# Two-stage transformer forward pass with attention mixers, experts and modulated norms

A Trainium2 kernel in Tile, and a series of changes to it. Each change is traced through the code, then its result is given.

`main` carries 256 tokens of width 1024 in the two SBUF tiles `self.x` through two layers of `mixer1` and a dense or eight-expert feed-forward, a final norm, and then two layers of three blocks whose norms use rows that `ada` computes in the background. Weights arrive by `nc.sync.dma_start` in `raw` tiles; `split` turns each into a high and a low `F32R` part, and `mm3` sums three matmuls per product in a PSUM tile. ScalarE and VectorE evacuate PSUM, and `resid` defers the residual addition to the next `norm` or to `final`. `moe` always runs `experts(0)` and runs `experts(1)` under `tc.If(n > P)` when an expert has more than 128 tokens. Each tag has a fixed number of slots, and the waits between engines are generated from the recorded reads and writes of every tile.

## The inputs

The reference program's inputs, by name, type and shape:

~~~text
x: float32 [1, 256, 1024]
norm_mix: float32 [2, 1024]
w_in: float32 [2, 1024, 2048]
w_pool: float32 [2, 4, 128, 128]
pool_scale: float32 [2, 512]
attn_gain: float32 [2, 512]
w_out: float32 [2, 1024, 1024]
norm_ffn: float32 [2, 1024]
ffn_wg: float32 [1, 1024, 2816]
ffn_wu: float32 [1, 1024, 2816]
ffn_wd: float32 [1, 2816, 1024]
w_router: float32 [1, 1024, 8]
moe_wg: float32 [1, 8, 1024, 3584]
moe_wu: float32 [1, 8, 1024, 3584]
moe_wd: float32 [1, 8, 3584, 1024]
final_norm: float32 [1024]
c_2: float32 [1, 1024]
w_ada_2: float32 [2, 1024, 9216]
b_ada_2: float32 [2, 9216]
norm_g_2: float32 [2, 3, 1024]
w_in_2: float32 [2, 1024, 3656]
qk_g_2: float32 [2, 4, 64]
out_g_2: float32 [2, 1024]
w_out_2: float32 [2, 1024, 1024]
ffn_w1_2: float32 [2, 2, 1024, 2816]
ffn_w3_2: float32 [2, 2, 1024, 2816]
ffn_w2_2: float32 [2, 2, 2816, 1024]
~~~

## The kernel

This version passes the check below. Parts that the changes do not touch are left out, as marked.

~~~python
import math
from contextlib import ExitStack
import numpy as np
import concourse.bass as bass
import concourse.bacc as _bacc
import concourse.mybir as mybir
from concourse.tile import TileContext
F32 = mybir.dt.float32
F32R = mybir.dt.float32r
I32 = mybir.dt.int32
AF = mybir.ActivationFunctionType
ALU = mybir.AluOpType
AX = mybir.AxisListType
P = 128
D = 1024
S = 256
KC = D // P
DH = 64
EPS = 1e-6
FF1 = 2816
FFE = 3584
NE = 8
NEG = -float(2.0 ** 100)
MARK = -3.0e38
STOP = None
SKIP = False
# ... lines 27 to 29 left out
FINE_R, FINE_1, FINE_2 = 2, 1, 1
ORDER1 = (("dn", "dn"), ("acc", "trp"), "UcdAV0hgzB1y23ba", (0, 4))
ORDER = "IKOrrAV0fB13WC2SDT"
def _consts():
# ... lines 34 to 60 left out
    ang = t.astype(np.float32)[:, None] * inv[None, :]
    cos, sin = np.cos(ang).astype(np.float32), np.sin(ang).astype(np.float32)
    rope = np.stack([np.concatenate([cos, cos], 1), np.concatenate([-sin, sin], 1)], 1)
    rope = np.ascontiguousarray(rope.reshape(2, P, 2, 16).transpose(1, 0, 2, 3))
    pri = np.tile((NE - np.arange(NE, dtype=np.float32))[None, None, :], (P, 2, 1))
    return {"k_pool": pool, "k_lnc": lnc, "k_tri": tri, "k_mk": mk, "k_rope": rope, "k_pri": pri}
class K:
    def __init__(self, ctx, tc, a, out):
        self.tc, self.nc, self.a, self.out = tc, tc.nc, a, out
        nc = self.nc
        sb = ctx.enter_context(tc.tile_pool(name="sb", bufs=1))
        ps = ctx.enter_context(tc.tile_pool(name="ps", bufs=1, space=bass.MemoryType.PSUM))
        self.sb, self.ps = sb, ps
        self.dr = ctx.enter_context(tc.tile_pool(name="dr", bufs=1, space=bass.MemoryType.DRAM))
        self.n = 0
        self.bg = []
        self.debt = 0.0
        self.resid = None
        self.fine = 1
        self.half = sb.tile([P, 1], F32, name="half")
        nc.vector.memset(self.half, -0.5)
        self.x = [sb.tile([P, D], F32, name=f"x{t}") for t in range(2)]
        for hf in range(2):
            s = slice(hf * 512, hf * 512 + 512)
            nc.sync.dma_start(self.x[0][:, s], a["x"][0, 0:P, s])
        self.A = self.bc_row(a["norm_mix"][0])
        tri = sb.tile([P, 4, P], F32, name="tri")
        nc.sync.dma_start(tri, a["k_tri"])
        self.ident, self.causal, self.negtri, self.negones = tri[:, 0], tri[:, 1], tri[:, 2], tri[:, 3]
        nc.sync.dma_start(self.x[1], a["x"][0, P:2 * P, :])
        self.tri = tri
    def consts(self):
        nc, sb, a = self.nc, self.sb, self.a
        mk = self.tp([P, 2, P])
        nc.sync.dma_start(mk, a["k_mk"][:, 0:2])
        rr = sb.tile([P, 4, P], F32R, name="rr")
        nc.scalar.activation(rr[:, 0:2], self.tri[:, 0:2], AF.Copy)
        nc.scalar.activation(rr[:, 2:4], mk, AF.Copy)
        self.identr, self.causalr, self.strictr, self.onesr = rr[:, 0], rr[:, 1], rr[:, 2], rr[:, 3]
        self.rope = sb.tile([P, 2, 2, 16], F32, name="rope")
        nc.sync.dma_start(self.rope, a["k_rope"])
        cc = sb.tile([P, KC], F32, name="cc")
        nc.sync.dma_start(cc, a["c_2"].rearrange("o (p k) -> p (o k)", p=P))
        self.sc = sb.tile([P, KC], F32, name="sc")
        nc.scalar.activation(self.sc, cc, AF.Silu)
    def nm(self, s):
        self.n += 1
        return f"{s}_{self.n}"
    def t(self, tag, shape, dt=F32, bufs=1):
        return self.sb.tile(shape, dt, name=self.nm(tag), tag=tag, bufs=bufs)
    def ts(self, shape=(P, 512), dt=F32):
        return self.t("ts", list(shape), dt, TS)
    def tp(self, shape=(P, 512), dt=F32):
        return self.t("tp", list(shape), dt, TP)
    def lt(self, shape=(P, 512), dt=F32):
        return self.t("lt", list(shape), dt, LT)
    def t1(self, shape=(P, 256), dt=F32):
        return self.t("t1", list(shape), dt, T1)
    def h4(self, shape=(P, D), dt=F32):
        return self.t("h4", list(shape), dt, H4)
    def hT(self):
        return self.t("hT", [P, KC, P], F32R, HT)
    def qk(self, shape=(P, 4, S)):
        return self.t("qk", list(shape), F32, QK)
    def row(self):
        return self.t("row", [P, D], F32, ROW)
    def sm(self, n):
        return self.t("sm", [P, n], F32, 16)
    def acc(self):
        return self.ps.tile([P, 512], F32, name=self.nm("acc"), tag="acc", bufs=2)
    def tra(self):
        return self.ps.tile([P, 512], F32, name=self.nm("tra"), tag="tra", bufs=1)
    def trp(self):
        return self.ps.tile([P, 512], F32, name=self.nm("trp"), tag="trp", bufs=1)
    def dn(self):
        return self.ps.tile([P, 512], F32, name=self.nm("dn"), tag="dn", bufs=4)
    def bc_to(self, dst, ap):
        self.nc.sync.dma_start(dst, bass.AP(tensor=ap.tensor, offset=ap.offset, ap=[[0, P], [1, dst.shape[1]]]))
    def bc_row(self, ap):
        r = self.row()
        self.bc_to(r, ap)
        return r
    def run_bg(self, n=1):
        self.debt += n
        n = int(self.debt)
        self.debt -= n
        while n > 0 and self.bg:
            try:
                next(self.bg[0])
                n -= 1
            except StopIteration:
                self.bg.pop(0)
    def drain_bg(self):
        self.debt = 0.0
        self.run_bg(10 ** 9)
        self.debt = 0.0
    def raw(self, shape):
        return self.t("raw", list(shape), F32, RAW)
    def split(self, src, shape):
        nc = self.nc
        hi = self.t("whi", list(shape), F32R, WB)
        lo = self.t("wlo", list(shape), F32R, WB)
        nc.scalar.activation(hi, src, AF.Copy)
        if len(shape) == 2:
            w = D // self.fine
            for c in range(0, D, w):
                nc.vector.tensor_tensor(lo[:, c:c + w], src[:, c:c + w], hi[:, c:c + w], op=ALU.subtract)
        elif self.fine == 1:
            nc.vector.tensor_tensor(lo, src, hi, op=ALU.subtract)
        else:
            w = 2 * shape[2] // self.fine
            for j in range(2):
                for c in range(0, shape[2], w):
                    nc.vector.tensor_tensor(lo[:, j, c:c + w], src[:, j, c:c + w], hi[:, j, c:c + w], op=ALU.subtract)
        return hi, lo
    def load_cols(self, pieces, n):
        nc = self.nc
        res = []
        for h in range(4):
            r = self.raw([P, 2, n])
            o = 0
            for ap in pieces:
                m = ap.shape[1]
                nc.sync.dma_start(r[:, :, o:o + m], ap[h * 256:(h + 1) * 256, :].rearrange("(k p) n -> p k n", p=P))
                o += m
            hi, lo = self.split(r, [P, 2, n])
            res += [(hi[:, 0], lo[:, 0]), (hi[:, 1], lo[:, 1])]
        return res
    def load_rows(self, ap, n):
        res = []
        for c in range(n):
            r = self.raw([P, D])
            self.nc.sync.dma_start(r, ap[c * P:(c + 1) * P, :])
            res.append(self.split(r, [P, D]))
        return res
    def mm3(self, out, l, r, first, last):
        nc = self.nc
        nc.tensor.matmul(out, l[0], r[0], start=first, stop=False)
        nc.tensor.matmul(out, l[0], r[1], start=False, stop=False)
        nc.tensor.matmul(out, l[1], r[0], start=False, stop=last)
    def rstd(self, ss, n):
        nc = self.nc
        ms = self.sm(1)
        if n == 2:
            nc.vector.tensor_scalar(ms, ss[:, 0:1], ss[:, 1:2], EPS, op0=ALU.add, op1=ALU.add)
        else:
            nc.vector.tensor_scalar(ms, ss, EPS, None, op0=ALU.add)
        r = self.sm(1)
        nc.gpsimd.tensor_tensor(r, ms, self.half, op=ALU.pow)
        return r
    def row_rstd(self, src, n, junk):
        w = min(n, 512)
        k = n // w
        ss = self.sm(k)
        for c in range(k):
            s = slice(c * w, (c + 1) * w)
            self.nc.scalar.activation(junk[:, s], src[:, s], AF.Square, scale=1.0 / math.sqrt(n),
                                      accum_out=ss[:, c:c + 1])
        return self.rstd(ss, k)
    def flush(self, tb):
        if self.resid:
            for hf in range(2):
                self.resid(tb, hf)
            if tb:
                self.resid = None
    def norm(self, tb, A, sh=None):
        nc = self.nc
        self.flush(tb)
        h = self.h4()
        rs = self.row_rstd(self.x[tb], D, h)
        for c in range(2):
            s = slice(c * 512, c * 512 + 512)
            nc.vector.scalar_tensor_tensor(h[:, s], self.x[tb][:, s], rs, A[:, s], op0=ALU.mult, op1=ALU.mult)
            if sh is not None:
                nc.vector.tensor_tensor(h[:, s], h[:, s], sh[:, s], op=ALU.add)
        return h
    def transpose_split(self, h, hi, lo, c0, n, tags):
        nc = self.nc
        for j in range(0, n, 4):
            m = min(4, n - j)
            p = tags[(j // 4) % len(tags)]()
            for c in range(m):
                nc.tensor.transpose(p[:, c * P:(c + 1) * P], h[:, (j + c) * P:(j + c + 1) * P], self.ident)
            pv = p[:, :m * P].rearrange("p (c t) -> p c t", t=P)
            d = slice(c0 + j, c0 + j + m)
            nc.scalar.activation(hi[:, d, :], pv, AF.Copy)
            nc.vector.tensor_tensor(lo[:, d, :], pv, hi[:, d, :], op=ALU.subtract)
    def norm_T(self, A, sh=None):
        hT = []
        for tb in range(2):
            h = self.norm(tb, A, sh)
            hi, lo = self.hT(), self.hT()
            self.transpose_split(h, hi, lo, 0, KC, (self.trp, self.tra))
            hT.append((hi, lo))
        return hT
    def proj(self, hT, w, n, evac):
        for tb in range(len(hT)):
            p = self.acc()
            hi, lo = hT[tb]
            for k in range(KC):
                self.mm3(p[:, :n], (hi[:, k], lo[:, k]), w[k], k == 0, k == KC - 1)
            evac(tb, p[:, :n])
    def rows_acc(self, dn, aT, w, first, last):
        n = len(w)
        for tb in range(len(dn)):
            pairs = [(c, hf) for hf in range(2) for c in range(n)] if last else \
                    [(c, hf) for c in range(n) for hf in range(2)]
            for c, hf in pairs:
                s = slice(hf * 512, hf * 512 + 512)
                self.mm3(dn[tb][hf], (aT[tb][0][:, c], aT[tb][1][:, c]), (w[c][0][:, s], w[c][1][:, s]),
                         first and c == 0, last and c == n - 1)
    def add_x(self, tb, hf, p, g=None, f=1.0):
        nc = self.nc
        s = slice(hf * 512, hf * 512 + 512)
        x = self.x[tb][:, s]
        if g is None:
            nc.vector.tensor_tensor(x, p, x, op=ALU.add)
        else:
            t = self.tp()
            nc.vector.scalar_tensor_tensor(t, p, f, g[:, s], op0=ALU.mult, op1=ALU.mult)
            nc.vector.tensor_tensor(x, t, x, op=ALU.add)
    def gated(self, hT, wg, wu, o, n, tb_done, bg=0):
        nc = self.nc
        w = self.load_cols([wg[:, o:o + n]], n)
        sg = []
        def silu(tb, p):
            s = self.tp()
            nc.scalar.activation(s[:, :n], p, AF.Silu)
            sg.append(s)
        self.proj(hT, w, n, silu)
        self.run_bg(bg)
        w = self.load_cols([wu[:, o:o + n]], n)
        def mult(tb, p):
            nc.vector.tensor_tensor(sg[tb][:, :n], p, sg[tb][:, :n], op=ALU.mult)
            tb_done(tb, sg[tb])
        self.proj(hT, w, n, mult)
        self.run_bg(bg)
    def swiglu(self, hT, wg, wu, wd, ff, dn, ntb, bg=0, hook=None, pend=None):
        r = ff % 512
        groups = ([(0, r)] if r else []) + [(o, 512) for o in range(r, ff, 512)]
        def down(item, last):
            aT, o, n, first = item
            w = self.load_rows(wd[o:o + n, :], n // P)
            self.rows_acc(dn, aT, w, first, last)
        for gi, (o, n) in enumerate(groups):
            if gi == 0 and pend is not None:
                continue
            aT = []
            def split(tb, s):
                ah = self.ts([P, 4, P], F32R)
                al = self.ts([P, 4, P], F32R)
                self.transpose_split(s, ah, al, 0, n // P, ((self.trp, self.tra)[tb],))
                aT.append((ah, al))
            self.gated(hT, wg, wu, o, n, split, bg)
            if hook is not None:
                hook(gi)
# ... lines 317 to 320 left out
        down(pend, True)
    def dense_ffn(self, A, sh, wg, wu, wd, g=None, f=1.0, bg=0):
        hT = self.norm_T(A, sh)
        dn = [[self.dn() for _ in range(2)] for _ in range(2)]
        self.swiglu(hT, wg, wu, wd, FF1, dn, 2, bg)
        self.drain_bg()
        g = g() if g else None
        self.resid = lambda tb, hf: self.add_x(tb, hf, dn[tb][hf], g, f)
    def transposes_to(self, src, dst, tb, scale=None):
        nc = self.nc
        n = dst.shape[1]
        p = self.trp()
        for c in range(n):
            nc.tensor.transpose(p[:, c * P:(c + 1) * P], src[:, c * P:(c + 1) * P], self.ident)
        pv = p[:, :n * P].rearrange("p (c t) -> p c t", t=P)
        nc.scalar.activation(dst[:, :, tb * P:(tb + 1) * P], pv, AF.Copy)
    def softmax_pv(self, tb, qT, kT, v, v0, bias, o, stag, ptag):
# ... lines 338 to 341 left out
        pv = ptag()
        den = self.sm(nh)
        order = list(range(0, nh, 2)) + list(range(1, nh, 2))
        per = min(per, nh // 2)
        for h0 in range(0, nh, per):
            hs = per
            sp = stag()
            for i in range(hs):
# ... lines 350 to 354 left out
                bias(c)
            nm = self.sm(hs)
            nc.vector.tensor_reduce(nm, sp[:, :hs * kw].rearrange("p (h k) -> p h k", k=kw), axis=AX.X,
                                    op=ALU.max, negate=True)
            pr = self.ts()
            for i in range(hs):
                c = slice(i * kw, (i + 1) * kw)
                nc.scalar.activation(pr[:, c], sp[:, c], AF.Exp, bias=nm[:, i:i + 1],
                                     accum_out=den[:, order[h0 + i]:order[h0 + i] + 1])
            nb = hs * (tb + 1)
            tp = self.tra()
            for b in range(nb):
                nc.tensor.transpose(tp[:, b * P:(b + 1) * P], pr[:, b * P:(b + 1) * P], self.ident)
            pT = self.ts()
            nc.vector.tensor_copy(pT[:, :nb * P], tp[:, :nb * P])
            for i in range(hs):
                h = order[h0 + i]
                for kb in range(tb + 1):
                    b = i * (tb + 1) + kb
                    nc.tensor.matmul(pv[:, h * DH:(h + 1) * DH], pT[:, b * P:(b + 1) * P],
                                     v[kb][:, v0 + h * DH:v0 + (h + 1) * DH], start=kb == 0, stop=kb == tb)
        rd = self.sm(nh)
        nc.vector.reciprocal(rd, den)
        nc.vector.tensor_tensor(o.rearrange("p (h d) -> p h d", d=DH),
                                pv[:, :nh * DH].rearrange("p (h d) -> p h d", d=DH),
                                rd[:, :, None].to_broadcast([P, nh, DH]), op=ALU.mult)
    def ev_pairs(self, dst):
        nc = self.nc
        def f(tb, p):
            t = self.tp()
            nc.scalar.activation(t[:, 0:256], p[:, 0:256], AF.Copy, scale=0.125)
            nc.scalar.activation(t[:, 256:512], p[:, 256:512], AF.Copy)
            self.transposes_to(t, dst, tb)
        return f
# ... lines 389 to 394 left out
        def bias_table():
            if l == 0:
                self.consts()
            lnf = self.tp([P, 384])
            nc.sync.dma_start(lnf, a["k_lnc"])
            nc.scalar.activation(lnh, lnf, AF.Copy)
            nc.vector.tensor_tensor(lnl, lnf, lnh, op=ALU.subtract)
# ... lines 402 to 405 left out
        def bias(off, kw):
            def f(c):
                nc.tensor.matmul(c, self.identr, lnh[:, off:off + kw], start=False, stop=False, skip_group_check=True)
                nc.tensor.matmul(c, self.identr, lnl[:, off:off + kw], start=False, stop=True, skip_group_check=True)
            return f
        yT = [(self.hT(), self.hT()) for _ in range(2)]
        q, gains = {}, {}
        def p_qk(hb):
            q[hb] = self.qk()
            c = 512 + hb * 256
            w = self.load_cols([w_in[:, c:c + 256], w_in[:, c + 512:c + 768]], 512)
            self.proj(hT, w, 512, self.ev_pairs(q[hb]))
        def p_to(c, dst):
            w = self.load_cols([w_in[:, c:c + 512]], 512)
            self.proj(hT, w, 512, lambda tb, p: nc.scalar.activation(dst[tb], p, AF.Copy))
        def heads(hb, tb, stag, ptag):
            self.softmax_pv(tb, q[hb], q[hb][:, 2:4], v, hb * 256, bias(tb * P, P * (tb + 1)),
                            o[tb][:, hb * 256:(hb + 1) * 256], stag, ptag)
        def gain(name):
            gains[name] = self.lt()
            self.bc_to(gains[name], a[name][l])
# ... lines 427 to 439 left out
        def row_out(src, name, tb, c0):
            rs = self.row_rstd(src, 512, self.tp())
            nc.vector.scalar_tensor_tensor(src, src, rs, gains[name], op0=ALU.mult, op1=ALU.mult)
            self.transpose_split(src, yT[tb][0], yT[tb][1], c0, 4, (self.tra,))
        def pool_out(tb):
            p = self.trp()
            for g in range(4):
                nc.tensor.matmul(p[:, g * P:(g + 1) * P], q["d"][:, g, tb * P:(tb + 1) * P], q["w"][:, g], start=True,
                                 stop=True)
            z = self.tp()
            nc.vector.tensor_copy(z, p)
            row_out(z, "pool_scale", tb, 0)
# ... lines 452 to 466 left out
    def moe(self, A):
# ... lines 468 to 496 left out
        def w16(name):
            return self.t(name, [P, 2, NE], F32, 1)
        def w2(name):
            return self.t(name, [P, 2, 1], F32, 1)
        def bc(t):
            return t.to_broadcast([P, 2, NE])
        def top(src, m, oh):
            v = w16("v")
            r = w2("r")
            nc.vector.tensor_reduce(m, src, axis=AX.X, op=ALU.max)
            nc.vector.tensor_tensor(v, src, bc(m), op=ALU.is_equal)
            nc.vector.tensor_tensor(v, v, pri, op=ALU.mult)
            nc.vector.tensor_reduce(r, v, axis=AX.X, op=ALU.max)
            nc.vector.tensor_tensor(oh, v, bc(r), op=ALU.is_equal)
# ... lines 511 to 523 left out
        nc.vector.tensor_tensor(tmp, oh2, bc(g2), op=ALU.mult)
        nc.vector.tensor_tensor(gate, gate, tmp, op=ALU.add)
        nc.vector.tensor_tensor(sel, oh1, oh2, op=ALU.add)
        p = self.dn()
        nc.tensor.matmul(p[:, 0:NE], before, sel[:, 0], start=True, stop=True)
        nc.tensor.matmul(p[:, NE:2 * NE], before, sel[:, 1], start=True, stop=False)
        nc.tensor.matmul(p[:, NE:2 * NE], ones, sel[:, 0], start=False, stop=True)
        nc.tensor.matmul(p[:, 2 * NE:3 * NE], ones, sel[:, 0], start=True, stop=False)
        nc.tensor.matmul(p[:, 2 * NE:3 * NE], ones, sel[:, 1], start=False, stop=True)
        pos = w16("pos")
        nc.vector.scalar_tensor_tensor(pos, p[:, 0:2 * NE].rearrange("p (b e) -> p b e", e=NE), 1.0, sel,
                                       op0=ALU.add, op1=ALU.mult)
        nc.vector.tensor_scalar(pos, pos, -1.0, None, op0=ALU.add)
        cmax = self.t("cmax", [P, 1], F32, 1)
        nc.vector.tensor_reduce(cmax, p[:, 2 * NE:3 * NE], axis=AX.X, op=ALU.max)
        cnt = self.t("cnt", [P, 1], I32, 1)
        nc.vector.tensor_copy(cnt, cmax)
        def experts(blk):
            if blk:
                posb = self.t("posb", [P, 2, NE], F32, 1)
                nc.vector.tensor_scalar(posb, pos, -float(P * blk), None, op0=ALU.add)
            else:
                posb = pos
            def onehot(e):
                pe = self.t1([P, 2, P], F32R)
                for tb in range(2):
                    nc.vector.tensor_scalar(pe[:, tb], iota, posb[:, tb, e:e + 1], None, op0=ALU.is_equal)
                q = self.tra()
                for tb in range(2):
                    nc.tensor.transpose(q[:, tb * P:(tb + 1) * P], pe[:, tb].bitcast(F32), self.ident)
                pt = self.t1([P, 2, P], F32R)
                nc.scalar.activation(pt, q[:, :2 * P].rearrange("p (b t) -> p b t", t=P), AF.Copy)
                return pe, pt
            def gather(dst, src, pe, tag):
                for j in range(0, dst.shape[1], 4):
                    q = tag()
                    for c in range(4):
                        for tb in range(2):
                            nc.tensor.matmul(q[:, c * P:(c + 1) * P], src[tb][:, (j + c) * P:(j + c + 1) * P],
                                             pe[:, tb], start=tb == 0, stop=tb == 1)
                    nc.scalar.activation(dst[:, j:j + 4, :], q.rearrange("p (c t) -> p c t", t=P), AF.Copy)
            def tokens(pe, tag):
                g = []
                for i in range(2):
                    xg = self.hT()
                    gather(xg, [hr[0][i], hr[1][i]], pe, tag)
                    g.append(xg)
                return tuple(g)
            def prep(e):
                pe, pt = onehot(e)
                return tokens(pe, self.tra), pt
            first = None
            if blk:
                nxt = [prep(0)]
            else:
                pe, pt = onehot(0)
                parts = []
                def split(tb, s):
                    hi, lo = self.ts(dt=F32R), self.ts(dt=F32R)
                    nc.scalar.activation(hi, s, AF.Copy)
                    nc.vector.tensor_tensor(lo, s, hi, op=ALU.subtract)
                    parts.append((hi, lo))
                self.fine = FINE_R
                self.gated(hT, a["moe_wg"][0, 0], a["moe_wu"][0, 0], 0, 512, split)
                self.fine = 1
                nxt = [(tokens(pe, self.dn), pt)]
                aT = []
                for i in range(2):
                    d = self.ts([P, 4, P], F32R)
                    gather(d, [parts[0][i], parts[1][i]], pe, self.tra)
                    aT.append(d)
                first = ([tuple(aT)], 0, 512, True)
            for e in range(NE):
                xg, pt = nxt[0]
                def hook(gi):
                    if gi == 3 and e + 1 < NE:
                        nxt[0] = prep(e + 1)
                dn = [[self.dn() for _ in range(2)]]
                self.swiglu([xg], a["moe_wg"][0, e], a["moe_wu"][0, e], a["moe_wd"][0, e], FFE, dn, 1, hook=hook,
                            pend=None if e else first)
                for hf in range(2):
                    s = slice(hf * 512, hf * 512 + 512)
                    yh = self.ts(dt=F32R)
                    yl = self.ts(dt=F32R)
                    nc.scalar.activation(yh, dn[0][hf], AF.Copy)
                    nc.vector.tensor_tensor(yl, dn[0][hf], yh, op=ALU.subtract)
                    for tb in range(2):
                        q = self.tra()
                        nc.tensor.matmul(q, pt[:, tb], yh, start=True, stop=False)
                        nc.tensor.matmul(q, pt[:, tb], yl, start=False, stop=True)
                        x = self.x[tb][:, s]
                        nc.vector.scalar_tensor_tensor(x, q, gate[:, tb, e:e + 1], x, op0=ALU.mult, op1=ALU.add)
        experts(0)
        n = nc.values_load(cnt[0:1, 0:1], min_val=0, max_val=S)
        with tc.If(n > P):
            experts(1)
    def ada(self, l, i, seg, key, mode):
        nc, a = self.nc, self.a
        w = a["w_ada_2"][l].rearrange("(p k) n -> p k n", k=KC)[:, :, seg * D:(seg + 1) * D]
        acc = self.h4()
        for k in range(KC):
            r = self.raw([P, D])
            nc.sync.dma_start(r, w[:, k, :])
            if k == 0:
                nc.vector.tensor_scalar(acc, r, self.sc[:, 0:1], None, op0=ALU.mult)
            else:
                nc.vector.scalar_tensor_tensor(acc, r, self.sc[:, k:k + 1], acc, op0=ALU.mult, op1=ALU.add)
            if k < KC - 1:
                yield
        dst = self.rows[l, i, key] = self.dr.tile([1, D], F32, name=self.nm("mod"), tag=self.nm("mod"))
        row = acc[0:1, :]
        b = self.raw([1, D])
        g = self.raw([1, D]) if mode == "scale" else None
        nc.sync.dma_start(b, a["b_ada_2"][l:l + 1, seg * D:(seg + 1) * D])
        if mode == "scale":
            nc.sync.dma_start(g, a["norm_g_2"][l, i:i + 1])
        for hf in range(2):
            s = slice(hf * 512, hf * 512 + 512)
            hi = self.tp(dt=F32R)
            lo = self.tp(dt=F32R)
            nc.scalar.activation(hi, acc[:, s], AF.Copy)
            nc.vector.tensor_tensor(lo, acc[:, s], hi, op=ALU.subtract)
            p = self.tra()
            nc.tensor.matmul(p, self.onesr, hi, start=True, stop=False)
            nc.tensor.matmul(p, self.onesr, lo, start=False, stop=True)
            nc.vector.tensor_tensor(row[:, s], p[0:1, :], b[:, s], op=ALU.add)
            if mode == "scale":
                nc.vector.scalar_tensor_tensor(row[:, s], row[:, s], 1.0, g[:, s], op0=ALU.add, op1=ALU.mult)
        nc.sync.dma_start(dst, row)
        yield
    def mod_row(self, l, i, key):
        return self.bc_row(self.rows[l, i, key][0])
    def head_norm(self, src, nh, gain_ap, dst):
        nc = self.nc
        sq = self.tp() if nh > 4 else self.t1()
        nc.scalar.activation(sq[:, :nh * DH], src, AF.Square, scale=0.125)
        ms, rs, t = self.sm(nh), self.sm(nh), self.sm(nh)
        nc.vector.tensor_reduce(ms, sq[:, :nh * DH].rearrange("p (h d) -> p h d", d=DH), axis=AX.X, op=ALU.add)
        nc.vector.tensor_scalar(ms, ms, EPS, None, op0=ALU.add)
        with self.tc.issue_after(self.pre):
            nc.scalar.activation(t, ms, AF.Ln)
            nc.scalar.activation(rs, t, AF.Exp, scale=-0.5)
        nc.vector.tensor_tensor(t, rs, rs, op=ALU.mult)
        nc.vector.tensor_tensor(t, t, ms, op=ALU.mult)
        nc.vector.tensor_scalar(t, t, -0.5, 1.5, op0=ALU.mult, op1=ALU.add)
        nc.vector.tensor_tensor(rs, rs, t, op=ALU.mult)
        d3 = dst.rearrange("p (h d) -> p h d", d=DH)
        nc.vector.tensor_tensor(d3, src.rearrange("p (h d) -> p h d", d=DH),
                                rs[:, :, None].to_broadcast([P, nh, DH]), op=ALU.mult)
        gain_ap(dst)
    def do_rope(self, x3, nh, tb):
        nc = self.nc
        cs = self.rope[:, tb, 0][:, None, :].to_broadcast([P, nh, 16])
        sn = self.rope[:, tb, 1]
        u = self.t("rp", [P, 8, 16], F32, 2)[:, :nh]
        w = self.t("rp", [P, 8, 16], F32, 2)[:, :nh]
        nc.vector.tensor_tensor(w[:, :, 0:8], x3[:, :, 8:16], sn[:, None, 0:8].to_broadcast([P, nh, 8]), op=ALU.mult)
        nc.vector.tensor_tensor(w[:, :, 8:16], x3[:, :, 0:8], sn[:, None, 8:16].to_broadcast([P, nh, 8]), op=ALU.mult)
        nc.vector.tensor_tensor(u, x3[:, :, 0:16], cs, op=ALU.mult)
        nc.vector.tensor_tensor(x3[:, :, 0:16], u, w, op=ALU.add)
    def mixer2(self, l, A, sh, g2):
        nc, a = self.nc, self.a
        w_in = a["w_in_2"][l]
        self.fine = FINE_2
        qkg = self.t("qkg", [P, 4, DH], F32, 1)
        src = a["qk_g_2"][l]
        nc.sync.dma_start(qkg, bass.AP(tensor=src.tensor, offset=src.offset, ap=[[0, P], [DH, 4], [1, DH]]))
        nc.vector.tensor_scalar(qkg[:, 0:4:2], qkg[:, 0:4:2], 0.125, None, op0=ALU.mult)
        og = self.bc_row(a["out_g_2"][l])
        hT = self.norm_T(A, sh)
        oT = []
        self.pre = None
        def copy(t, p):
            act = nc.scalar.activation(t, p, AF.Copy)
            if self.pre is None:
                with self.tc.issue_after(act.ins):
                    self.pre = nc.scalar.preload_act_table_set("natural_log_exp_and_others").ins
        def finish(tb, c0, src):
            def gain(dst):
                nc.vector.tensor_tensor(dst, dst, og[:, c0 * P:(c0 + 2) * P], op=ALU.mult)
            on = self.t1([P, 256])
            self.head_norm(src, 4, gain, on)
            self.transpose_split(on, oT[tb][0], oT[tb][1], c0, 2, (self.tra,))
        kiT = self.lt([P, 1, S])
        vb = self.lt([P, 2, 256])
        vb = [vb[:, 0], vb[:, 1]]
        wi = [self.sm(8) for _ in range(2)]
        def ev_qi(tb, p):
            t = self.tp()
            copy(t, p)
            self.do_rope(t.rearrange("p (h d) -> p h d", d=DH), 8, tb)
            self.transposes_to(t, q["i"], tb)
        def ev_vb(tb, p):
            copy(vb[tb], p[:, 0:256])
            nc.vector.tensor_copy(wi[tb], p[:, 320:328])
            t = self.tp([P, P])
            nc.scalar.activation(t[:, 0:64], p[:, 256:320], AF.Copy)
            self.do_rope(t[:, 0:64].rearrange("p (h d) -> p h d", d=DH), 1, tb)
            nc.vector.tensor_copy(t[:, 64:128], t[:, 0:64])
            self.transposes_to(t, kiT, tb)
# ... lines 724 to 761 left out
        def both():
            yield from select(0)
            yield from select(1)
        sel = both()
        def run_sel(n):
            for _ in range(n):
                next(sel, None)
        def ev_qk(dst, gi):
            def f(tb, p):
                t = self.tp()
                t3 = t.rearrange("p (h d) -> p h d", d=DH)
                def gain(d):
                    d4 = d.rearrange("p (a h d) -> p a h d", a=2, d=DH)
                    for i in range(2):
                        nc.vector.tensor_tensor(d4[:, i], d4[:, i],
                                                qkg[:, gi + i][:, None, :].to_broadcast([P, 4, DH]), op=ALU.mult)
                copy(t, p)
                self.head_norm(t, 8, gain, t)
                self.do_rope(t3, 8, tb)
                self.transposes_to(t, dst, tb)
            return f
        def attend(tb, qk, v, bias, c0):
            o = self.t1([P, 256])
            self.softmax_pv(tb, qk, qk[:, 2:4], v, 0, bias, o, self.dn, self.dn)
            finish(tb, c0, o)
        def stick(hb, qk, ztag, ptag):
            pv = ptag()
            for h in range(4):
                lo = (h % 2) * DH
                qh, kh = qk[lo:lo + DH, h // 2], qk[lo:lo + DH, 2 + h // 2]
                z = ztag()
                kw = dict(skip_group_check=True)
# ... lines 794 to 799 left out
                with self.tc.issue_after(self.pre):
                    nc.scalar.activation(e, e, AF.Exp, scale=-1.0)
                    nc.scalar.activation(e, e, AF.Ln, bias=1.0)
                nc.vector.scalar_tensor_tensor(e, z[:, :384], 0.0, e, op0=ALU.max, op1=ALU.add)
                nc.tensor.matmul(z[:, 0:256], self.negtri, e[:, 0:256], start=False, stop=False, **kw)
                nc.tensor.matmul(z[:, 128:256], self.negones, e[:, 256:384], start=False, stop=False, **kw)
                nc.tensor.matmul(z[:, 256:384], self.negtri, e[:, 256:384], start=False, stop=True, **kw)
                am = self.ts([P, 384])
                nc.scalar.activation(am, z[:, :384], AF.Exp)
                hv = slice(hb * 256 + h * DH, hb * 256 + (h + 1) * DH)
                o0, o1 = pv[:, h * DH:(h + 1) * DH], pv[:, 256 + h * DH:256 + (h + 1) * DH]
                nc.tensor.matmul(o0, am[:, 0:128], vc[0][:, hv], start=True, stop=True)
# ... lines 812 to 816 left out
        def proj_c(hb):
            qk = self.qk()
            c = 2120 + hb * 256
            w = self.load_cols([w_in[:, c:c + 256], w_in[:, c + 512:c + 768]], 512)
            self.proj(hT, w, 512, self.ev_pairs(qk))
            return qk
        va = self.lt([P, 2, 256])
        va = [va[:, 0], va[:, 1]]
        vc = [self.lt() for _ in range(2)]
        q = {}
        def p_index():
            q["i"] = self.qk()
            w = self.load_cols([w_in[:, 1536:2048]], 512)
            self.proj(hT, w, 512, ev_qi)
        def p_key():
            w = self.load_cols([w_in[:, 1280:1536], w_in[:, 2048:2120]], 328)
            self.proj(hT, w, 328, ev_vb)
        def p_qk(key, gi):
            q[key] = self.qk()
            w = self.load_cols([w_in[:, 384 * gi:384 * gi + 512]], 512)
            self.proj(hT, w, 512, ev_qk(q[key], gi))
        def p_va():
            w = self.load_cols([w_in[:, 512:768]], 256)
            self.proj(hT, w, 256, lambda tb, p: copy(va[tb], p))
        def p_vc():
            w = self.load_cols([w_in[:, 3144:3656]], 512)
            self.proj(hT, w, 512, lambda tb, p: copy(vc[tb], p))
        def outs():
            for _ in range(2):
                oT.append((self.hT(), self.hT()))
        def att_a(tb):
            kw = P * (tb + 1)
            def bias(c):
                nc.tensor.matmul(c[:, kw - P:kw], self.identr, self.causalr, start=False, stop=True,
                                 skip_group_check=True)
            attend(tb, q["a"], va, bias, 0)
        def att_b(tb):
            kw = P * (tb + 1)
            def bias(c):
                nc.tensor.matmul(c, self.identr, br[tb][:, :kw], start=False, stop=True, skip_group_check=True)
            attend(tb, q["b"], vb, bias, 2)
        def p_c(hb):
            q[hb] = proj_c(hb)
        steps = {"A": lambda: p_qk("a", 0), "B": lambda: p_qk("b", 2), "I": p_index, "K": p_key, "V": p_va, "W": p_vc,
                 "O": outs, "0": lambda: att_a(0), "1": lambda: att_a(1), "2": lambda: att_b(0), "3": lambda: att_b(1),
                 "C": lambda: p_c(0), "D": lambda: p_c(1), "S": lambda: stick(0, q[0], self.dn, self.dn),
                 "T": lambda: stick(1, q[1], self.acc, self.trp), "f": lambda: run_sel(100), "s": lambda: run_sel(SEL),
                 "r": lambda: run_sel(2)}
        for c in ORDER:
            steps[c]()
        dn = [[self.dn() for _ in range(2)] for _ in range(2)]
        order = [(0, 4), (4, 4)]
        for i, (c, n) in enumerate(order):
            w = self.load_rows(a["w_out_2"][l][c * P:(c + n) * P, :], n)
            t = [(oT[tb][0][:, c:c + n], oT[tb][1][:, c:c + n]) for tb in range(2)]
            self.rows_acc(dn, t, w, i == 0, i == 1)
        self.fine = 1
        g2 = g2()
        self.resid = lambda tb, hf: self.add_x(tb, hf, dn[tb][hf], g2)
    def final(self):
        for tb in range(2):
            for hf in range(2):
                if self.resid:
                    self.resid(tb, hf)
                s = slice(hf * 512, hf * 512 + 512)
                self.nc.sync.dma_start(self.out[0, tb * P:(tb + 1) * P, s], self.x[tb][:, s])
    def rows_for(self, l, i, what):
        for w in what:
            seg, mode = {"A": (3 * i + 1, "scale"), "s": (3 * i, "shift"), "g": (3 * i + 2, "gate")}[w]
            self.bg.append(self.ada(l, i, seg, w, mode))
    def stop(self, s):
        return STOP is not None and STOP == s
    def main(self):
        nc, a = self.nc, self.a
        st = 0
        self.rows = {}
        self.rows_for(0, 0, "Asg")
        for l in range(0 if SKIP else 2):
            self.mixer1(l, self.bc_row(a["norm_mix"][l]) if l else self.A)
            if self.stop(st):
                return self.final()
            st += 1
            A = self.bc_row(a["norm_ffn"][l])
            if l == 0:
                self.dense_ffn(A, None, a["ffn_wg"][0], a["ffn_wu"][0], a["ffn_wd"][0], bg=BG0)
            else:
                self.moe(A)
            if self.stop(st):
                return self.final()
            st += 1
        if SKIP:
            st = 4
            self.consts()
        fn = self.bc_row(a["final_norm"])
        for tb in range(2):
            self.flush(tb)
            rs = self.row_rstd(self.x[tb], D, self.h4())
            nc.vector.scalar_tensor_tensor(self.x[tb], self.x[tb], rs, fn, op0=ALU.mult, op1=ALU.mult)
        if self.stop(st):
            return self.final()
        st += 1
        for l in range(2):
            for i in range(3):
                self.drain_bg()
                if i == 0:
                    self.rows_for(l, 1, "Asg")
                    self.rows_for(l, 2, "As")
                elif i == 2:
                    self.rows_for(l, 2, "g")
                    if l == 0:
                        self.rows_for(1, 0, "Asg")
                A, sh = self.mod_row(l, i, "A"), self.mod_row(l, i, "s")
                if i == 1:
                    self.mixer2(l, A, sh, lambda: self.mod_row(l, i, "g"))
                else:
                    j = i // 2
                    self.dense_ffn(A, sh, a["ffn_w1_2"][l, j], a["ffn_w3_2"][l, j], a["ffn_w2_2"][l, j],
                                   lambda: self.mod_row(l, i, "g"), 0.5, BG1)
                if self.stop(st):
                    self.drain_bg()
                    return self.final()
                st += 1
        self.final()
def kernel(**inputs):
    from concourse.bass_utils import run_bass_kernel_spmd
    nc = _bacc.Bacc("TRN2", target_bir_lowering=False, num_devices=1)
    arrays = {k: np.ascontiguousarray(np.asarray(v)) for k, v in inputs.items()}
    arrays.update(_consts())
    aps = {k: nc.dram_tensor(k, v.shape, mybir.dt.from_np(v.dtype), kind="ExternalInput").ap()
           for k, v in arrays.items()}
    out = nc.dram_tensor("out", (1, S, D), F32, kind="ExternalOutput").ap()
# ... lines 948 to 953 left out
~~~

## The check

Each version is built for the chip and then run in the instruction-level simulator with its race detector on. The run must end, and the outputs must be finite and agree with the reference within bounds. A version can fail by a data race (a PSUM bank conflict among them), a semaphore race, a deadlock, NaN or inf, wrong values, a read of memory that it has not written, or a refusal by the build. The simulator fills memory that was never written with NaN and refuses most reads of bytes that still belong to an earlier tile. Tile gives a tile its slot at its first write; tiles of one tag take their slots in the order in which the code first writes them, while other ready work may be reordered; a deadlock over slots is found when the kernel is built.

## Change 1, to the kernel above

This one passes the check and is taken as given; some later changes start from it.

~~~diff
--- before.py
+++ after.py
@@ -873,6 +873,30 @@
         self.fine = 1
         g2 = g2()
         self.resid = lambda tb, hf: self.add_x(tb, hf, dn[tb][hf], g2)
+    def next_rows(self):
+        self.drain_bg()
+        self.fn = self.bc_row(self.a["final_norm"])
+        self.A = self.mod_row(0, 0, "A")
+        self.w0 = self.load_cols([self.a["ffn_w1_2"][0, 0][:, 0:FF1 % 512]], FF1 % 512)
+    def final_norm(self, tb, junk):
+        nc = self.nc
+        x, t = self.x[tb], self.qk([P, D])
+        ss = self.sm(2)
+        r1 = self.row_rstd(x, D, junk)
+        for c in range(2):
+            s = slice(c * 512, c * 512 + 512)
+            nc.vector.tensor_tensor(t[:, s], x[:, s], self.fn[:, s], op=ALU.mult)
+            nc.scalar.activation(junk[:, s], t[:, s], AF.Square, scale=1.0 / math.sqrt(D), accum_out=ss[:, c:c + 1])
+        q, r2 = self.sm(1), self.sm(1)
+        nc.vector.tensor_tensor(q, r1, r1, op=ALU.mult)
+        nc.vector.tensor_scalar(r2, ss[:, 0:1], ss[:, 1:2], q, op0=ALU.add, op1=ALU.mult)
+        nc.vector.tensor_scalar(r2, r2, EPS, None, op0=ALU.add)
+        nc.gpsimd.tensor_tensor(r2, r2, self.half, op=ALU.pow)
+        nc.vector.tensor_tensor(r2, r2, r1, op=ALU.mult)
+        nc.vector.tensor_scalar(x, t, r1, None, op0=ALU.mult)
+        if tb:
+            self.source = None
+        return t, r2
     def final(self):
         for tb in range(2):
             for hf in range(2):
~~~

## Change 2, on top of change 1

~~~diff
--- before.py
+++ after.py
@@ -76,6 +76,8 @@
         self.bg = []
         self.debt = 0.0
         self.resid = None
+        self.source = None
+        self.w0 = None
         self.fine = 1
         self.half = sb.tile([P, 1], F32, name="half")
         nc.vector.memset(self.half, -0.5)
@@ -173,16 +175,18 @@
                 for c in range(0, shape[2], w):
                     nc.vector.tensor_tensor(lo[:, j, c:c + w], src[:, j, c:c + w], hi[:, j, c:c + w], op=ALU.subtract)
         return hi, lo
-    def load_cols(self, pieces, n):
-        nc = self.nc
+    def fetch_cols(self, pieces, n, h, tag=None):
+        r = (tag or self.raw)([P, 2, n])
+        o = 0
+        for ap in pieces:
+            m = ap.shape[1]
+            self.nc.sync.dma_start(r[:, :, o:o + m], ap[h * 256:(h + 1) * 256, :].rearrange("(k p) n -> p k n", p=P))
+            o += m
+        return r
+    def load_cols(self, pieces, n, ahead=None):
         res = []
         for h in range(4):
-            r = self.raw([P, 2, n])
-            o = 0
-            for ap in pieces:
-                m = ap.shape[1]
-                nc.sync.dma_start(r[:, :, o:o + m], ap[h * 256:(h + 1) * 256, :].rearrange("(k p) n -> p k n", p=P))
-                o += m
+            r = ahead[h] if ahead else self.fetch_cols(pieces, n, h)
             hi, lo = self.split(r, [P, 2, n])
             res += [(hi[:, 0], lo[:, 0]), (hi[:, 1], lo[:, 1])]
         return res
@@ -227,10 +231,13 @@
         nc = self.nc
         self.flush(tb)
         h = self.h4()
-        rs = self.row_rstd(self.x[tb], D, h)
+        if self.source:
+            x, rs = self.source(tb, h)
+        else:
+            x, rs = self.x[tb], self.row_rstd(self.x[tb], D, h)
         for c in range(2):
             s = slice(c * 512, c * 512 + 512)
-            nc.vector.scalar_tensor_tensor(h[:, s], self.x[tb][:, s], rs, A[:, s], op0=ALU.mult, op1=ALU.mult)
+            nc.vector.scalar_tensor_tensor(h[:, s], x[:, s], rs, A[:, s], op0=ALU.mult, op1=ALU.mult)
             if sh is not None:
                 nc.vector.tensor_tensor(h[:, s], h[:, s], sh[:, s], op=ALU.add)
         return h
@@ -281,7 +288,7 @@
             nc.vector.tensor_tensor(x, t, x, op=ALU.add)
     def gated(self, hT, wg, wu, o, n, tb_done, bg=0):
         nc = self.nc
-        w = self.load_cols([wg[:, o:o + n]], n)
+        w, self.w0 = self.load_cols([wg[:, o:o + n]], n, self.w0), None
         sg = []
         def silu(tb, p):
             s = self.tp()
@@ -608,12 +615,13 @@
                     nc.scalar.activation(yh, dn[0][hf], AF.Copy)
                     nc.vector.tensor_tensor(yl, dn[0][hf], yh, op=ALU.subtract)
                     for tb in range(2):
-                        q = self.tra()
+                        q = (self.tra if e < NE - 1 else self.dn)()
                         nc.tensor.matmul(q, pt[:, tb], yh, start=True, stop=False)
                         nc.tensor.matmul(q, pt[:, tb], yl, start=False, stop=True)
                         x = self.x[tb][:, s]
                         nc.vector.scalar_tensor_tensor(x, q, gate[:, tb, e:e + 1], x, op0=ALU.mult, op1=ALU.add)
         experts(0)
+        self.next_rows()
         n = nc.values_load(cnt[0:1, 0:1], min_val=0, max_val=S)
         with tc.If(n > P):
             experts(1)
@@ -877,7 +885,8 @@
         self.drain_bg()
         self.fn = self.bc_row(self.a["final_norm"])
         self.A = self.mod_row(0, 0, "A")
-        self.w0 = self.load_cols([self.a["ffn_w1_2"][0, 0][:, 0:FF1 % 512]], FF1 % 512)
+        n = FF1 % 512
+        self.nw = [self.fetch_cols([self.a["ffn_w1_2"][0, 0][:, :n]], n, h, self.lt) for h in range(4)]
     def final_norm(self, tb, junk):
         nc = self.nc
         x, t = self.x[tb], self.qk([P, D])
@@ -949,7 +958,8 @@
                     self.rows_for(l, 2, "g")
                     if l == 0:
                         self.rows_for(1, 0, "Asg")
-                A, sh = self.mod_row(l, i, "A"), self.mod_row(l, i, "s")
+                A = self.A if (l, i) == (0, 0) else self.mod_row(l, i, "A")
+                sh = self.mod_row(l, i, "s")
                 if i == 1:
                     self.mixer2(l, A, sh, lambda: self.mod_row(l, i, "g"))
                 else:
~~~

The change calls `next_rows` before the conditional `experts(1)`, prefetches weights into `lt` tiles, adds `source` and `w0` paths, and moves the last expert's `q` to `dn`. Two things are to be checked: whether the `row` tile in `self.A` holds the `(0, 0)` scale row until `norm` reads it, and whether the `dn` tiles for `q` get slots while `dn[0][hf]` is still being read.

`next_rows` runs in `moe`, at `l` = 1, after `mixer1` took the first `self.A` at `l` = 0. Its `drain_bg`, after that of `dense_ffn` at `l` = 0, leaves `ada` past `nc.sync.dma_start(dst, row)`, so `self.rows[0, 0, "A"]` exists and `mod_row` reads that tile after its write. `self.fn` and the four `lt` tiles of `self.nw` get no reader, because `self.source` and `self.w0` stay `None`; each slot returns after its load. `self.A` then lives beside `fn`, with `mk` as a third `row` tile until the conditional ends, and after the final norm beside `sh`, like the `A` and `sh` that `norm` reads together in the version it starts from. The scale row is intact when `norm` reads it.

The tag `dn` has `bufs=4`. At `e` = 7 the pair `dn[0]` takes two slots, and the pair of `e` = 6 is freed by its `yh` and `yl`. The four `q` tiles can pass through the other two, each freed by its `scalar_tensor_tensor`, which awaits no `dn` slot. A [128, 512] fp32 tile fills a bank, and the Trainium skill's page on PSUM says a starting matmul clears written-bits in its own bank only, so `dn[0][1]` keeps its sum.

Verdict: it passes the check.

Result: the version passed the check.

## Change 3, to the kernel above

~~~diff
--- before.py
+++ after.py
@@ -925,7 +925,8 @@
                     self.rows_for(l, 2, "g")
                     if l == 0:
                         self.rows_for(1, 0, "Asg")
-                A, sh = self.mod_row(l, i, "A"), self.mod_row(l, i, "s")
+                A = self.A if (l, i) == (0, 0) else self.mod_row(l, i, "A")
+                sh = self.mod_row(l, i, "s")
                 if i == 1:
                     self.mixer2(l, A, sh, lambda: self.mod_row(l, i, "g"))
                 else:
~~~

The change makes the second stage's first block take its scale row from `self.A` in place of a fresh `mod_row(l, i, "A")`. Two things are to be checked: whether `self.A` holds the modulated scale row of block `(0, 0)` when `norm` reads it there, and whether the `row` slot behind `self.A` can stay taken until that read while later `bc_row` tiles get theirs.

`__init__` sets `self.A = self.bc_row(a["norm_mix"][0])`, the gain of the first mixer's norm, and `main` hands it to `mixer1` at `l` = 0. The modulated row of block `(0, 0)` takes another way: `ada` stores its DRAM tile in `self.rows[l, i, key]`, and `mod_row` broadcasts that into a fresh `row` tile. The new line skips `mod_row` for the key `"A"` exactly at `(0, 0)`, so `norm` multiplies by `norm_mix[0]` where (1 + scale) times `norm_g_2` belongs.

The release of a tile waits for all its accessors, and that `norm` is now one, so the slot behind `self.A` stays taken and its bytes stay those first loaded. In `main`, the two `norm_ffn` rows, the second `norm_mix`, `fn` and `sh` follow, and the same tag holds `ln` in `mixer1` and `mk` in `moe`; each is read without needing a later row, so the two slots beside `self.A` serve them. The read is thus allowed and finite.

All 1024 channels of `h` carry the wrong gain, `sh` is added on top, and `dense_ffn` puts the result into `self.x` through `resid`. The outputs are wrong values.

Verdict: it gives wrong values.

Result: the version gave wrong values.

~~~text
output 0 (1, 256, 1024): relative error 1.245e+00 (under 2e-2 is asked for); farthest at (0, 13, 696): 29.910083770751953 for -23.235082626342773
~~~

## Change 4, on top of change 1

~~~diff
--- before.py
+++ after.py
@@ -608,12 +608,13 @@
                     nc.scalar.activation(yh, dn[0][hf], AF.Copy)
                     nc.vector.tensor_tensor(yl, dn[0][hf], yh, op=ALU.subtract)
                     for tb in range(2):
-                        q = self.tra()
+                        q = (self.tra if e < NE - 1 else self.dn)()
                         nc.tensor.matmul(q, pt[:, tb], yh, start=True, stop=False)
                         nc.tensor.matmul(q, pt[:, tb], yl, start=False, stop=True)
                         x = self.x[tb][:, s]
                         nc.vector.scalar_tensor_tensor(x, q, gate[:, tb, e:e + 1], x, op0=ALU.mult, op1=ALU.add)
         experts(0)
+        self.next_rows()
         n = nc.values_load(cnt[0:1, 0:1], min_val=0, max_val=S)
         with tc.If(n > P):
             experts(1)
@@ -877,7 +878,7 @@
         self.drain_bg()
         self.fn = self.bc_row(self.a["final_norm"])
         self.A = self.mod_row(0, 0, "A")
-        self.w0 = self.load_cols([self.a["ffn_w1_2"][0, 0][:, 0:FF1 % 512]], FF1 % 512)
+        self.nw = self.load_cols([self.a["ffn_w1_2"][0, 0][:, 0:FF1 % 512]], FF1 % 512)
     def final_norm(self, tb, junk):
         nc = self.nc
         x, t = self.x[tb], self.qk([P, D])
~~~

The change calls `next_rows` before the conditional `experts(1)`, stores its split weight columns in `self.nw`, and moves the last expert's `q` from `tra` to `dn`. Two things are to be checked: whether the `whi` and `wlo` tiles in `self.nw` free their slots for the `split` calls that follow, and whether the `dn` tiles for `q` get slots beside `dn[0][0]` and `dn[0][1]`.

`FF1 % 512` is 256, so `load_cols` in `next_rows` makes four tiles each of `raw`, `whi` and `wlo`. `self.fine` is 1 there, so `split` reads `hi` once, in the single `subtract` that writes `lo`. `gated` calls `load_cols` itself and takes nothing from `self.nw`, so no matmul reads these tiles. Each `whi` slot returns after its `subtract` and each `wlo` slot after its write, and neither waits for anything in the conditional. The rows `self.fn` and `self.A` are likewise only written: `main` makes fresh rows with `bc_row` and `mod_row`, and `mixer1` took the first `self.A` at `l` = 0.

`dn` has `bufs=4`, and the last expert's `dn[0][0]` and `dn[0][1]` hold two. The two of `e` = 6 return once its `yh` and `yl` are formed. The four `q` tiles are first written one after another; each takes two matmuls and one `scalar_tensor_tensor` into `self.x`, and none of these waits for another `dn` slot. So the two free slots can serve all four, and `yh` and `yl` for `hf` = 1 still read an untouched `dn[0][1]`. The sums into `self.x` are unchanged.

Verdict: it passes the check.

Result: the version passed the check.
